# A change to a kernel

A Trainium2 kernel in Tile. Each change is traced through the code before it is run; then its result is given, and at the end why.

## The inputs

From the reference program:

~~~python
D_MODEL = 2048
BATCH = 1
SEQ = 1024
DEPTH = 1
D_MIX = D_MODEL
POOL_WIDTH = D_MIX // 2
N_POOL_GROUPS = 4
POOL_GROUP_WIDTH = POOL_WIDTH // N_POOL_GROUPS
POOL_WINDOWS = (2, 4, 8, 16)
ATTN_WIDTH = D_MIX - POOL_WIDTH
HEAD_DIM = 128
N_HEADS = ATTN_WIDTH // HEAD_DIM
N_KV_HEADS = 2
HEAD_GROUP = N_HEADS // N_KV_HEADS
IDX_HEADS = 16
IDX_DIM = 64
TOPK_MAX = 256
ATTN_BLOCK = 128
N_BUCKETS = 32
MAX_DISTANCE = 128
N_GROUPS = 4
EXPERTS_PER_GROUP = 8
N_EXPERTS = N_GROUPS * EXPERTS_PER_GROUP
TOPK_EXPERTS = 2
D_EXPERT = D_MODEL // 4
MOE_BLOCK = 128
EPS = 1e-6
NEG_INF = -1e30
P_IN = (POOL_WIDTH + N_HEADS * HEAD_DIM + 2 * N_KV_HEADS * HEAD_DIM
        + IDX_HEADS * IDX_DIM + IDX_DIM + IDX_HEADS)
kernel_name = "hybrid_pool_dsa_hmoe_block"
_drawn_inputs = setup_inputs
def setup_inputs(seed: int = 0) -> dict:
    key = jax.random.key(seed)
    ks = jax.random.split(key, 20)
    f32 = jnp.float32
    nrm = lambda k, shape, sc: jax.random.normal(k, shape, f32) * sc
    return {
        "x": nrm(ks[0], (BATCH, SEQ, D_MODEL), 1.0),
        "c": nrm(ks[1], (BATCH, D_MODEL), 1.0),
        "w_ada": nrm(ks[2], (DEPTH, D_MODEL, 6 * D_MODEL), 0.5 * D_MODEL ** -0.5),
        "b_ada": nrm(ks[3], (DEPTH, 6 * D_MODEL), 0.02),
        "g_mix": 1.0 + nrm(ks[4], (DEPTH, D_MODEL), 0.05),
        "w_in": nrm(ks[5], (DEPTH, D_MODEL, P_IN), D_MODEL ** -0.5),
        "w_pool": nrm(ks[6], (DEPTH, N_POOL_GROUPS, POOL_GROUP_WIDTH, POOL_GROUP_WIDTH), POOL_GROUP_WIDTH ** -0.5),
        "pool_scale": 1.0 + nrm(ks[7], (DEPTH, POOL_WIDTH), 0.1),
        "rel_bias": nrm(ks[8], (N_BUCKETS, N_HEADS), 0.5),
        "w_out": nrm(ks[9], (DEPTH, D_MIX, D_MODEL), D_MIX ** -0.5),
        "g_ffn": 1.0 + nrm(ks[10], (DEPTH, D_MODEL), 0.05),
        "w_group": nrm(ks[11], (DEPTH, D_MODEL, N_GROUPS), D_MODEL ** -0.5),
        "b_group": nrm(ks[12], (DEPTH, N_GROUPS), 0.01),
        "w_router": nrm(ks[13], (DEPTH, D_MODEL, N_EXPERTS), D_MODEL ** -0.5),
        "b_router": nrm(ks[14], (DEPTH, N_EXPERTS), 0.01),
        "w_gate": nrm(ks[15], (DEPTH, N_EXPERTS, D_MODEL, D_EXPERT), D_MODEL ** -0.5),
        "w_up": nrm(ks[16], (DEPTH, N_EXPERTS, D_MODEL, D_EXPERT), D_MODEL ** -0.5),
        "w_down": nrm(ks[17], (DEPTH, N_EXPERTS, D_EXPERT, D_MODEL), D_EXPERT ** -0.5),
        "g_final": 1.0 + nrm(ks[18], (D_MODEL,), 0.05),
    }
def setup_inputs(seed=0):
    import zlib
    import numpy as np
    out = dict(_drawn_inputs(seed))
    spreads = {}
    factors = {'g_mix': 3.957, 'rel_bias': 4.409, 'g_ffn': 3.101, 'b_group': 8.0, 'b_router': 8.0}
    for name, (base, spread) in spreads.items():
        noise = np.random.default_rng([zlib.crc32(name.encode()), seed]).standard_normal(out[name].shape)
        drawn = base * np.exp(spread * noise) if base else spread * noise
        out[name] = __import__('jax').numpy.asarray(drawn.astype(out[name].dtype))
    for name, factor in factors.items():
        out[name] = (out[name] * factor).astype(out[name].dtype)
    return out
~~~

## The kernel

This version passes the check below. Parts that the changes do not touch are left out, as marked.

~~~python
import math
from collections import deque
from contextlib import ExitStack
import concourse.bass as bass
import concourse.tile as tile
from concourse import mybir
from concourse._compat import with_exitstack
F32 = mybir.dt.float32
F32R = mybir.dt.float32r
BF16 = mybir.dt.bfloat16
I32 = mybir.dt.int32
AF = mybir.ActivationFunctionType
OP = mybir.AluOpType
AX = mybir.AxisListType
PSUM = bass.MemoryType.PSUM
DRAM = bass.MemoryType.DRAM
P = 128
D = 2048
KT = D // P
# ... lines 20 to 25 stand in the diff
DE = 512
EPS = 1e-6
NEG = -1e30
GONE = -3e38
C_U, C_Q, C_K, C_V, C_QI, C_KI = 0, 1024, 2048, 2304, 2560, 3584
WIN = (2, 4, 8, 16)
def t5_steps():
    out, nxt = [], 1
    for rel in range(16, 129):
        b = int(math.log(rel / 16) / math.log(8) * 16 + 1e-9)
        while nxt <= b and nxt <= 15:
            out.append(rel)
            nxt += 1
    return out
class Later:
    def __init__(self):
        self.q = deque()
    def add(self, cost, fn):
        self.q.append((cost, fn))
    def pump(self, ns):
        while self.q and ns > 0:
            c, fn = self.q.popleft()
            fn()
            if not isinstance(c, tuple):
                ns -= c
# ... lines 51 to 53 left out
    def drain(self):
        while self.q:
            self.q.popleft()[1]()
@with_exitstack
def hybrid_block(ctx, tc, x, c, w_ada, b_ada, g_mix, w_in, w_pool, pool_scale, rel_bias, w_out,
                 g_ffn, w_group, b_group, w_router, b_router, w_gate, w_up, w_down, g_final, out,
# ... lines 60 to 62 left out
    w_ada, b_ada, g_mix, w_in = w_ada[0], b_ada[0], g_mix[0], w_in[0]
    w_pool, pool_scale, w_out, g_ffn = w_pool[0], pool_scale[0], w_out[0], g_ffn[0]
    w_group, b_group, w_router, b_router = w_group[0], b_group[0], w_router[0], b_router[0]
    w_gate, w_up, w_down = w_gate[0], w_up[0], w_down[0]
    dbg = dbg or {}
    dram = ctx.enter_context(tc.tile_pool(name="dram", bufs=1, space=DRAM))
    def scratch(name, shape):
        return dbg[name] if name in dbg else dram.tile(shape, F32, name=name)
    qT_d = scratch("qT_d", [1024, S])
    yT_d = scratch("yT_d", [1024, S])
    oT_d = scratch("oT_d", [1024, S])
    kT_d = scratch("kT_d", [256, S])
# ... lines 75 to 80 stand in the diff
    rt = ctx.enter_context(tc.tile_pool(name="rt", bufs=1, side="right"))
    psum = ctx.enter_context(tc.tile_pool(name="psum", bufs=1, space=PSUM))
    def mm_ps():
        return psum.tile([P, 512], F32, name="mm", bufs=4)
    def tr_ps():
        return psum.tile([P, 512], F32, name="tr", bufs=4)
    def split(hi, lo, src):
        nc.scalar.copy(hi, src)
        nc.vector.tensor_sub(lo, src, hi.bitcast(F32))
    def mm3(o, a, b, first, last):
        nc.tensor.matmul(o, a[0], b[0], start=first, stop=False)
        nc.tensor.matmul(o, a[0], b[1], start=False, stop=False)
        nc.tensor.matmul(o, a[1], b[0], start=False, stop=last)
    ident = cst.tile([P, P], F32, name="ident")
    before = cst.tile([P, P], BF16, name="before")
    onesb = cst.tile([P, P], BF16, name="onesb")
    nc.vector.memset(onesb, 1.0)
    ones = cst.tile([P, 32], F32, name="ones")
    nc.vector.memset(ones, 1.0)
    pid = cst.tile([P, 1], F32, name="pid")
    nc.gpsimd.iota(pid, pattern=[[0, 1]], base=0, channel_multiplier=1,
                   allow_small_or_imprecise_dtypes=True)
# ... lines 103 to 111 left out
    cs = cst.tile([P, KT], F32, name="cs")
# ... lines 113 to 115 left out
    w_ada_v = w_ada.rearrange("(p k) n -> p k n", k=KT)
    a1 = cst.tile([P, KT], F32, name="a1")
    s1 = cst.tile([P, KT], F32, name="s1")
    psc = cst.tile([P, 8], F32, name="psc")
    later = Later()
    rows = Later()
    keep = ctx.enter_context(ExitStack())
    with ExitStack() as es:
        hp = es.enter_context(tc.tile_pool(name="hp", bufs=1))
        hTh = [hp.tile([P, S], F32R, name=f"hTh{k}") for k in range(KT)]
        xnT = [[hp.tile([P, 2, HT], F32, name="xnT", tag="ring", bufs=KT) for hf in range(2)] for k in range(KT // 2)]
        hTl = [[None, None] for _ in range(KT // 2)]
        def hl(k, hf):
            return hTl[k // 2][hf][:, k % 2, :]
        ev = es.enter_context(tc.tile_pool(name="ev", bufs=4))
        wst = es.enter_context(tc.tile_pool(name="wst", bufs=2))
        sm = es.enter_context(tc.tile_pool(name="sm", bufs=3))
        jp = wst.tile([P, P], I32, name="jp", tag="wraw")
        nc.gpsimd.iota(jp, pattern=[[1, P]], base=0, channel_multiplier=-1)
        nc.vector.tensor_scalar(ident, jp, 0.0, None, op0=OP.is_equal)
        nc.vector.tensor_scalar(before, jp, 0.0, None, op0=OP.is_gt)
        def evt():
            return ev.tile([P, 528], F32, name="ev")
        with ExitStack() as e0:
            st0 = e0.enter_context(tc.tile_pool(name="st0", bufs=1))
# ... lines 141 to 146 left out
            for t in range(NB):
# ... lines 148 to 159 left out
                for k2 in range(KT // 2):
# ... lines 161 to 164 left out
                    dst = xnT[k2][hf][:, :, tc_ * P:(tc_ + 1) * P]
# ... lines 166 to 180 left out
            for cw in (512, 512, 512, 256, 256):
# ... lines 182 to 185 left out
                for part in range(2):
                    c0 = (2048 if part == 0 else 0) + j0
                    pa = tr_ps()
                    for k0 in range(0, KT, kc):
                        wt = st0.tile([P, kc, cw], F32, name="wt", tag="wa", bufs=5)
# ... lines 191 to 204 left out
                nc.vector.scalar_tensor_tensor(a1[:, ks], t1[:, :nk], 1.0, gmx[:, ks], op0=OP.add, op1=OP.mult)
                nc.vector.tensor_add(s1[:, ks], cols[:, 4:4 + nk], bsh[:, ks])
                for k2 in range(k_done // 2, (k_done + nk) // 2):
                    for hf in range(2):
                        tk = slice(hf * HT, (hf + 1) * HT)
                        hs = []
                        for j in range(2):
                            k = k2 * 2 + j
                            h = evt()[:, :HT]
                            nc.vector.tensor_scalar(h, xnT[k2][hf][:, j, :], a1[:, k:k + 1], s1[:, k:k + 1],
                                                    op0=OP.mult, op1=OP.add)
                            hs.append(h)
                        hTl[k2][hf] = hp.tile([P, 2, HT], F32R, name="hTl", tag="ring", bufs=KT)
                        for j in range(2):
# ... lines 219 to 263 stand in the diff
            hi = wst.tile([P, nk, w], F32R, name="whi")
# ... lines 265 to 272 stand in the diff
                    tk = slice(hf * HT, (hf + 1) * HT)
# ... lines 274 to 281 stand in the diff
            def it():
                m8 = p2.tile([P, 8], F32, name="m8", bufs=2)
                nc.vector.max(m8, sc[b])
                nc.vector.match_replace(sc[b], m8, sc[b], GONE)
            def fin():
                nc.vector.tensor_scalar(sc[b], sc[b], -2e38, NEG, op0=OP.is_gt, op1=OP.mult)
            for _ in range(32):
# ... lines 289 to 296 stand in the diff
                nc.vector.memset(raw[:, :, 80:], 0.0)
                nc.sync.dma_start(raw[:, :, :80],
                                  w_in[k0 * P:(k0 + 8) * P, C_KI:C_KI + 80].rearrange("(k p) n -> p k n", p=P))
                hi = wst.tile([P, 8, P], F32R, name="whi")
                lo = wst.tile([P, 8, P], F32R, name="wlo")
                split(hi, lo, raw)
                for hf in range(2):
                    tk = slice(hf * HT, (hf + 1) * HT)
# ... lines 305 to 311 stand in the diff
                nc.scalar.copy(khs[64:128, tk], khs[0:64, tk].bitcast(F32))
                nc.scalar.copy(kls[64:128, tk], kls[0:64, tk].bitcast(F32))
                wr = evt()
                nc.scalar.mul(wr[0:16, :512], ps[hf][64:80, :], 1.0 / 32.0)
                pw = tr_ps()
# ... lines 317 to 395 stand in the diff
            nc.sync.dma_start(rb, rel_bias)
            nc.sync.dma_start(r31, bass.AP(tensor=rel_bias.tensor, offset=rel_bias.offset + 31 * NH,
                                           ap=[[0, 32], [1, NH]]))
            nc.gpsimd.iota(rl, pattern=[[-1, 384]], base=255, channel_multiplier=0,
                           allow_small_or_imprecise_dtypes=True)
            nc.vector.tensor_scalar(rl, rl, 0.0, None, op0=OP.max)
            nc.vector.tensor_scalar(bk, rl, 16.0, None, op0=OP.min)
            for th in t5_steps():
                nc.vector.scalar_tensor_tensor(bk, rl, float(th), bk, op0=OP.is_ge, op1=OP.add)
            nc.vector.tensor_scalar(bk, bk, pid[:32, :], None, op0=OP.is_equal)
            nc.vector.tensor_sub(rb, rb, r31)
            for h in range(NH):
                pb = tr_ps()
                nc.tensor.matmul(pb[:, :384], rb[:, h:h + 1].to_broadcast([32, P]), bk, start=True, stop=True)
# ... lines 410 to 445 stand in the diff
                            nc.gpsimd.iota(cn, pattern=[[1, 16]], base=1, channel_multiplier=0,
                                           allow_small_or_imprecise_dtypes=True)
# ... lines 448 to 467 stand in the diff
            nc.sync.dma_start(dbg["sc"][b * P:(b + 1) * P, :(b + 1) * P], sc[b])
        keep.close()
        return
    wo1 = ctx.enter_context(ExitStack())
    wp1 = wo1.enter_context(tc.tile_pool(name="wo1", bufs=1, reuse_waits="tile"))
    def out_chunk(k0, n4):
        raw = wp1.tile([P, 2, 512], F32, name="oraw", bufs=3)
        nc.sync.dma_start(raw, w_out[k0 * P:(k0 + 2) * P, n4 * 512:(n4 + 1) * 512].rearrange("(k p) n -> p k n", p=P))
        hi = wp1.tile([P, 2, 512], F32R, name="ohi", bufs=2)
        lo = wp1.tile([P, 2, 512], F32R, name="olo", bufs=2)
        split(hi, lo, raw)
        return hi, lo
    def load_mix(hf, k, pool):
        src = yT_d if k < 8 else oT_d
        mf = wp1.tile([P, HT], F32, name="mf", bufs=2)
        nc.sync.dma_start(mf, src[(k % 8) * P:(k % 8 + 1) * P, hf * HT:(hf + 1) * HT])
        h = pool.tile([P, HT], F32R, name=f"mh{k}")
        l = pool.tile([P, HT], F32R, name=f"ml{k}")
        split(h, l, mf)
        return h, l
    mix0 = {}
    with ExitStack() as es:
        at = es.enter_context(tc.tile_pool(name="at", bufs=1, reuse_waits="tile"))
        kTh = at.tile([P, 2, S], F32R, name="kTh")
        kTl = at.tile([P, 2, S], F32R, name="kTl")
        vh = at.tile([P, NB, 256], F32R, name="vh")
        vl = at.tile([P, NB, 256], F32R, name="vl")
        tb = at.tile([P, NH, 256], F32, name="tb")
# ... lines 496 to 505 stand in the diff
        def load_q(b):
            qf = at.tile([P, NH, P], F32, name="qf", bufs=1)
            qh = at.tile([P, NH, P], F32R, name="qh", bufs=2)
            ql = at.tile([P, NH, P], F32R, name="ql", bufs=2)
            nc.sync.dma_start(qf, qT_d[:, b * P:(b + 1) * P].rearrange("(h p) t -> p h t", p=P))
            split(qh, ql, qf)
            qs[b] = (qh, ql)
        def probs(b, g):
            later.drain_to(("topk", b))
# ... lines 515 to 517 left out
            pr = []
            for hh in range(4):
                h = g * 4 + hh
                mt = at.tile([P, 256], F32, name="mt", bufs=2)
                nc.gpsimd.tensor_add(mt[:, :n - n0], sc[b][:, n0:], tb[:, h, 256 - (n - n0):])
                L = at.tile([P, S], F32, name="L", bufs=8)
# ... lines 524 to 526 left out
                for c0 in range(0, n, 512):
                    w = min(512, n - c0)
                    ps = mm_ps()
# ... lines 530 to 543 left out
                else:
                    nc.vector.tensor_scalar_mul(L[:, :n], L[:, :n], st[:, 2:3])
                pr.append(L)
            return pr
        def weigh(b, g, pr):
            po = tr_ps()
            for s_ in range(b + 1):
                pt = tr_ps()
                for hh in range(4):
                    nc.tensor.transpose(pt[:, hh * P:(hh + 1) * P], pr[hh][:, s_ * P:(s_ + 1) * P], ident)
                ph = at.tile([P, 512], F32R, name="pTh", bufs=2)
                pl_ = at.tile([P, 512], F32R, name="pTl", bufs=2)
                split(ph, pl_, pt)
                gs = slice(g * P, (g + 1) * P)
                mm3(po, (vh[:, s_, gs], vl[:, s_, gs]), (ph, pl_), s_ == 0, s_ == b)
            oe = at.tile([P, 512], F32, name="oe", bufs=2)
# ... lines 560 to 565 stand in the diff
        load_kv(0)
        for h in range(NH):
            nc.sync.dma_start(tb[:, h, :], bass.AP(tensor=tb_d.tensor, offset=tb_d.offset + h * P * 384 + 127,
                                                   ap=[[383, P], [1, 256]]))
        for b, g in order:
            if g == 0 and b + 1 < NB:
                load_q(b + 1)
            if g == 0 and b == 1:
                load_kv(1)
# ... lines 575 to 580 stand in the diff
    keep.close()
    if dbg.get("stop") == "at":
        return
    def row_bc(t, src):
        nc.sync.dma_start(t, bass.AP(tensor=src.tensor, offset=src.offset, ap=[[0, P], [1, src.shape[-1]]]))
    oh = rt.tile([P, 2, NB, NE], F32, name="oh")
    gt = rt.tile([P, 2, NB], F32, name="gt")
    rk = rt.tile([P, 2, NB], F32, name="rk")
    cnt = rt.tile([P, NE], F32, name="cnt")
    sidx = rt.tile([P, NE], I32, name="sidx")
    sgat = rt.tile([P, NE], F32, name="sgat")
    with ExitStack() as es:
        wo = es.enter_context(tc.tile_pool(name="wo", bufs=1, reuse_waits="tile"))
        slot = wo.tile([P, P], F32, name="slot")
        nc.gpsimd.iota(slot, pattern=[[1, P]], base=0, channel_multiplier=0, allow_small_or_imprecise_dtypes=True)
# ... lines 596 to 614 stand in the diff
            nc.vector.tensor_reduce(tmp[:, n:n + 1], tmp[:, :n], axis=AX.X, op=OP.max)
            nc.vector.tensor_scalar(dst, tmp[:, :n], tmp[:, n:n + 1], None, op0=OP.is_equal)
# ... lines 617 to 623 stand in the diff
            g2 = wo.tile([P, D], F32, name="rw", bufs=2)
            row_bc(g2, g_ffn)
            nc.vector.scalar_tensor_tensor(a2, a2, 1.0, g2, op0=OP.add, op1=OP.mult)
        def router(t):
            rs = slice(t * P, (t + 1) * P)
            x1 = x1s.pop(t)
            nc.sync.dma_start(ya_d[rs, :], x1)
            ss = wo.tile([P, 2], F32, name="ss2", bufs=2)
            nc.vector.tensor_reduce(ss[:, 0:1], ssq[t], axis=AX.X, op=OP.add)
            rstd(ss[:, 1:2], ss[:, 0:1])
            h2 = wo.tile([P, D], F32, name="rw", bufs=2)
            hT = wo.tile([P, KT, P], F32, name="h2T", bufs=1)
# ... lines 636 to 642 stand in the diff
                    nc.tensor.transpose(pt[:, j * P:(j + 1) * P], h2[:, k * P:(k + 1) * P], ident)
                nc.scalar.copy(hT[:, k4 * 4:k4 * 4 + 4, :], pt.rearrange("p (a b) -> p a b", b=P))
            nc.sync.dma_start(h2_d[rs, :], h2)
            pl = tr_ps()
            for k in range(KT):
                nc.tensor.matmul(pl[:, :36], hT[:, k, :], wr[:, k, :], start=(k == 0), stop=(k == KT - 1))
            lg = wo.tile([P, 36], F32, name="lg", bufs=2)
            nc.vector.tensor_add(lg, pl[:, :36], br)
            if "lg" in dbg:
                nc.sync.dma_start(dbg["lg"][t * P:(t + 1) * P, :], lg)
            tm = wo.tile([P, NE + 1], F32, name="tm", bufs=2)
            o4 = wo.tile([P, 4], F32, name="o4", bufs=2)
            m = wo.tile([P, 8], F32, name="m", bufs=2)
            ex = wo.tile([P, 4], F32, name="ex", bufs=2)
            em = wo.tile([P, NE], F32, name="em", bufs=2)
            first_max(o4, lg[:, :4], tm, m[:, 0:1], 4)
            nc.vector.tensor_scalar(m[:, 1:2], m[:, 0:1], -1.0, None, op0=OP.mult)
            nc.scalar.activation(ex, lg[:, :4], AF.Exp, bias=m[:, 1:2], scale=1.0, accum_out=m[:, 2:3])
            nc.vector.tensor_scalar(o4, o4, 1.0, -NEG, op0=OP.subtract, op1=OP.mult)
            nc.vector.tensor_tensor(em.rearrange("p (g e) -> p g e", g=NG), lg[:, 4:].rearrange("p (g e) -> p g e", g=NG),
                                    o4[:, :, None].to_broadcast([P, NG, 8]), op=OP.add)
            first_max(oh[:, 0, t, :], em, tm, m[:, 3:4], NE)
            nc.vector.scalar_tensor_tensor(em, oh[:, 0, t, :], GONE, em, op0=OP.mult, op1=OP.add)
            first_max(oh[:, 1, t, :], em, tm, m[:, 4:5], NE)
            nc.vector.tensor_sub(m[:, 5:6], m[:, 4:5], m[:, 3:4])
            nc.scalar.activation(m[:, 5:6], m[:, 5:6], AF.Exp)
            nc.vector.scalar_tensor_tensor(m[:, 6:7], m[:, 5:6], 1.0, m[:, 2:3], op0=OP.add, op1=OP.mult)
            nc.vector.reciprocal(gt[:, 0, t:t + 1], m[:, 6:7])
# ... lines 671 to 681 stand in the diff
                        tt = slice(t * P, (t + 1) * P)
# ... lines 683 to 693 stand in the diff
                    ps = banks[n4]
                    accum(ps, n4, 8, KT)
                else:
                    ps = [mm_ps() for _ in range(4)]
                    accum(ps, n4, 0, KT)
                for t in range(4):
# ... lines 700 to 714 stand in the diff
        ptb = mm_ps()
        for t in range(NB):
            ab = wo.tile([P, NE], BF16, name=f"ab{t}")
            nc.vector.tensor_add(ab, oh[:, 0, t, :], oh[:, 1, t, :])
            av.append(ab)
            pp = tr_ps()
# ... lines 721 to 723 left out
            tok = wo.tile([P, 1], F32, name="tok", bufs=2)
            nc.vector.tensor_scalar(tok, pid, float(t * P - S), None, op0=OP.add)
            for j in range(2):
                scr = wo.tile([P, NE], F32, name="scr", bufs=2)
                nc.vector.scalar_tensor_tensor(scr, pp[:, :NE], 1.0, oh[:, j, t, :], op0=OP.mult, op1=OP.mult,
# ... lines 729 to 744 left out
        nc.vector.tensor_scalar(dmp, dmp, pid, float(S), op0=OP.mult, op1=OP.add)
# ... lines 746 to 751 left out
    def gather(mo, idx, fill=False):
# ... lines 753 to 769 left out
    def chunk(mo, src):
        raw = mo.tile([P, 4, 512], F32, name="raw", bufs=4)
        nc.sync.dma_start(raw, src)
        hi = mo.tile([P, 4, 512], F32R, name="hi", bufs=4)
        lo = mo.tile([P, 4, 512], F32R, name="lo", bufs=4)
        split(hi, lo, raw)
        return hi, lo
    def expert(mo, gt2, xh, xl, wg, wu, wd, idx, gate, nxt=None):
        pgu = []
        for w in (wg, wu):
            ps = mm_ps()
            for k0 in range(0, KT, 4):
                hi, lo = chunk(mo, w[k0 * P:(k0 + 4) * P, :].rearrange("(k p) n -> p k n", p=P))
# ... lines 783 to 798 left out
        py = [mm_ps() for _ in range(4)]
        for k in range(4):
            hi, lo = chunk(mo, wd[k * P:(k + 1) * P, :].rearrange("p (a n) -> p a n", n=512))
# ... lines 802 to 804 left out
        for n4 in range(4):
            ns = slice(n4 * 512, (n4 + 1) * 512)
# ... lines 807 to 810 left out
    with ExitStack() as es:
        mo = es.enter_context(tc.tile_pool(name="mo", bufs=1, reuse_waits="tile"))
# ... lines 813 to 818 left out
        for e in range(NE):
            nxt = (lambda e=e: gather(mo, sidx[:, e + 1:e + 2])) if e + 1 < NE else None
            xe = expert(mo, gt2, *xe, w_gate[e], w_up[e], w_down[e], sidx[:, e:e + 1], sgat[:, e:e + 1], nxt)
    NOV = 16
    with ExitStack() as es:
        ov = es.enter_context(tc.tile_pool(name="ov", bufs=1, reuse_waits="tile"))
        slot = ov.tile([P, P], F32, name="slot")
        nc.gpsimd.iota(slot, pattern=[[1, P]], base=0, channel_multiplier=0, allow_small_or_imprecise_dtypes=True)
        nb = ov.tile([P, NE], F32, name="nb")
        nc.vector.tensor_scalar(nb, cnt, float(P), None, op0=OP.is_gt)
# ... lines 829 to 845 left out
        nc.gpsimd.iota(ei, pattern=[[1, NE]], base=0, channel_multiplier=0, allow_small_or_imprecise_dtypes=True)
        nc.gpsimd.iota(od, pattern=[[1, NOV]], base=0, channel_multiplier=0, allow_small_or_imprecise_dtypes=True)
# ... lines 848 to 853 left out
        nc.vector.tensor_scalar(oj, oj, 1.0, float(P), op0=OP.add, op1=OP.mult)
# ... lines 855 to 857 left out
        with tc.For_i(0, nov, 1) as it:
            with ExitStack() as e2:
                lp = e2.enter_context(tc.tile_pool(name="lp", bufs=1))
# ... lines 861 to 884 left out
                ix = lp.tile([P, 1], I32, name="oix")
# ... lines 886 to 894 left out
    with ExitStack() as es:
        fn = es.enter_context(tc.tile_pool(name="fn", bufs=1, reuse_waits="tile"))
        gf = fn.tile([P, D], F32, name="gf")
        row_bc(gf, g_final)
        for t in range(NB):
            rows = slice(t * P, (t + 1) * P)
# ... lines 901 to 911 left out
def kernel(**inputs):
# ... lines 913 to 919 left out
    for name in _INS:
        a = _np.ascontiguousarray(inputs[name])
        arrays[f"in_{name}_dram"] = a
        args.append(nc.dram_tensor(f"in_{name}_dram", a.shape, _mybir.dt.from_np(a.dtype), kind="ExternalInput").ap())
    for i, (shape, dtype) in enumerate(_OUTS):
        dt = _mybir.dt.from_np(_np.dtype(dtype))
        args.append(nc.dram_tensor(f"out_{i}_dram", shape, dt, kind="ExternalOutput").ap())
# ... lines 927 to 930 left out
~~~

## The check

Each version is built for the chip and then run in the instruction-level simulator with its race detector on. The run must end, and the outputs must be finite and agree with the reference within bounds. A version can fail by a data race, a semaphore race, a deadlock, NaN or inf, wrong values, a read of memory that it has not written, or a refusal by the build. The simulator fills memory that was never written with NaN and refuses most reads of bytes that still belong to an earlier tile. Tile gives a tile its slot at its first write; tiles of one tag take their slots in the order in which the code first writes them, while other ready work may be reordered; a deadlock over slots is found when the kernel is built.

## Change 1, to the kernel above

~~~diff
--- before.py
+++ after.py
@@ -20,6 +20,7 @@
 S = 1024
 HT = 512
 NB = S // P
+PUMP, PUMP2 = 4, 12
 NH = 8
 NE = 32
 NG = 4
@@ -75,6 +76,7 @@
     v_d = scratch("v_d", [S, 256])
     tb_d = scratch("tb_d", [NH, P * 384])
     row_d = scratch("row_d", [4, D])
+    acc_d = scratch("acc_d", [4 * P, D])
     h2_d = scratch("h2_d", [S, D])
     ya_d = scratch("ya_d", [S + P, D])
     cst = ctx.enter_context(tc.tile_pool(name="cst", bufs=1))
@@ -219,45 +221,39 @@
                             split(hTh[k2 * 2 + j][:, tk], hTl[k2][hf][:, j, :], hs[j])
                 k_done += nk
         p2 = keep.enter_context(tc.tile_pool(name="p2", bufs=1, side="right", reuse_waits="tile"))
-        khs = p2.tile([P, S], F32R, name="khs")
-        kls = p2.tile([P, S], F32R, name="kls")
-        wi = p2.tile([P, NB, 16], F32, name="wi")
         sc = [p2.tile([P, (b + 1) * P], F32, name=f"sc{b}") for b in range(NB)]
-        def ada_row(queue, pool, r, tmp, cost):
-            acc = {}
-            def step(n4, k):
-                c0 = (r + 2) * D + n4 * 512
-                if k == 0:
-                    acc["a"] = pool.tile([P, 512], F32, name="adacc", bufs=2)
-                wt = pool.tile([P, 512], F32, name="adw", bufs=2)
-                nc.scalar.dma_start(wt, w_ada_v[:, k, c0:c0 + 512])
-                if k == 0:
-                    nc.scalar.mul(acc["a"], wt, cs[:, 0:1])
-                else:
-                    pr = pool.tile([P, 512], F32, name="adp", bufs=2)
-                    nc.scalar.mul(pr, wt, cs[:, k:k + 1])
-                    nc.gpsimd.tensor_add(acc["a"], acc["a"], pr)
-            def fin(n4, a):
-                c0 = (r + 2) * D + n4 * 512
-                pa = tr_ps()
-                nc.tensor.matmul(pa[:32, :], ones, a, start=True, stop=True)
-                ro, br = tmp(), tmp()
-                nc.sync.dma_start(br[0:1, :512], b_ada[c0:c0 + 512].rearrange("(o n) -> o n", o=1))
-                nc.vector.tensor_add(ro[0:1, :512], pa[0:1, :], br[0:1, :512])
-                nc.sync.dma_start(row_d[r:r + 1, n4 * 512:(n4 + 1) * 512], ro[0:1, :512])
-            hold = {}
-            def run(n4, k):
-                step(n4, k)
-                if k == KT - 1:
-                    hold[n4] = acc["a"]
-            def run_fin(n4):
-                fin(n4, hold.pop(n4))
-            for n4 in range(4):
-                for k in range(KT):
-                    queue.add(cost, lambda n4=n4, k=k: run(n4, k))
-                    if n4 and k == 11:
-                        queue.add(0, lambda n4=n4: run_fin(n4 - 1))
-            queue.add(0, lambda: run_fin(3))
+        ad = es.enter_context(tc.tile_pool(name="ad", bufs=1, reuse_waits="tile"))
+        W = 256
+        steps = [(r, n, k) for r in range(4) for n in range(D // W) for k in range(KT)]
+        adw, adp, acc = {}, {}, {}
+        def ada_load(i):
+            r, n, k = steps[i]
+            adw[i] = ad.tile([P, W], F32, name="adw", bufs=3)
+            tc.keep_in_program_order(
+                nc.sync.dma_start(adw[i], w_ada_v[:, k, (r + 2) * D + n * W:(r + 2) * D + (n + 1) * W]))
+        def ada_mul(i):
+            r, n, k = steps[i]
+            if k == 0:
+                acc[r, n] = ad.tile([P, W], F32, name="adacc", bufs=2)
+                dst = acc[r, n]
+            else:
+                dst = adp[i] = ad.tile([P, W], F32, name="adp", bufs=3)
+            nc.scalar.mul(dst, adw.pop(i), cs[:, k:k + 1])
+        def ada_add(i):
+            r, n, k = steps[i]
+            if k:
+                nc.gpsimd.tensor_add(acc[r, n], acc[r, n], adp.pop(i))
+            if k == KT - 1:
+                nc.sync.dma_start(acc_d[r * P:(r + 1) * P, n * W:(n + 1) * W], acc.pop((r, n)))
+        def ada(i):
+            if i < len(steps):
+                ada_load(i)
+            if 0 <= i - 2 < len(steps):
+                ada_mul(i - 2)
+            if 0 <= i - 4 < len(steps):
+                ada_add(i - 4)
+        for i in range(len(steps) + 4):
+            rows.add(1, lambda i=i: ada(i))
         def load_w(col0, k0, nk, w):
             raw = wst.tile([P, nk, w], F32, name="wraw")
             nc.sync.dma_start(raw, w_in[k0 * P:(k0 + nk) * P, col0:col0 + w].rearrange("(k p) n -> p k n", p=P))
@@ -265,8 +261,9 @@
             lo = wst.tile([P, nk, w], F32R, name="wlo")
             split(hi, lo, raw)
             return hi, lo
-        def col(col0):
+        def col(col0, per_chunk, fill=()):
             ps = [mm_ps(), mm_ps()]
+            done = 0
             for k0 in range(0, KT, 8):
                 hi, lo = load_w(col0, k0, 8, P)
                 for hf in range(2):
@@ -274,8 +271,12 @@
                     for k in range(8):
                         mm3(ps[hf], (hi[:, k, :], lo[:, k, :]), (hTh[k0 + k][:, tk], hl(k0 + k, hf)),
                             k0 + k == 0, k0 + k == KT - 1)
+                        at = k0 // 8 * 16 + hf * 8 + k + 1
+                        while done < len(fill) * at // 32:
+                            fill[done]()
+                            done += 1
                 later.pump(7000)
-                rows.pump(8)
+                rows.pump(per_chunk)
             return ps
         def topk(b):
             n = (b + 1) * P
@@ -289,8 +290,12 @@
                 later.add(2 * (n + 60) / 0.96, it)
             later.add(n / 1.9 + 60, fin)
             later.add(("topk", b), lambda: None)
-        with ExitStack() as e1:
+        e1 = ExitStack()
+        with e1:
             ix = e1.enter_context(tc.tile_pool(name="ix", bufs=1, reuse_waits="tile"))
+            khs = ix.tile([P, S], F32R, name="khs")
+            kls = ix.tile([P, S], F32R, name="kls")
+            wi = ix.tile([P, NB, 16], F32, name="wi")
             ps = [mm_ps(), mm_ps()]
             for k0 in range(0, KT, 8):
                 raw = wst.tile([P, 8, P], F32, name="wraw")
@@ -305,7 +310,7 @@
                     for k in range(8):
                         mm3(ps[hf], (hi[:, k, :], lo[:, k, :]), (hTh[k0 + k][:, tk], hl(k0 + k, hf)),
                             k0 + k == 0, k0 + k == KT - 1)
-            nxt = col(C_QI)
+            nxt = col(C_QI, PUMP)
             for hf in range(2):
                 tk = slice(hf * HT, (hf + 1) * HT)
                 split(khs[0:64, tk], kls[0:64, tk], ps[hf][0:64, :])
@@ -317,79 +322,6 @@
                 for t in range(4):
                     nc.tensor.transpose(pw[:, t * 16:(t + 1) * 16], wr[0:16, t * P:(t + 1) * P], ident[:16, :16])
                 nc.vector.tensor_copy(wi[:, hf * 4:hf * 4 + 4, :], pw[:, :64].rearrange("p (a b) -> p a b", b=16))
-            for m in range(8):
-                ps = nxt
-                for a in range(2):
-                    h = m * 2 + a
-                    r0 = a * 64
-                    hs, ls = slice(r0, r0 + 64), slice(64 - r0, 128 - r0)
-                    for hf in range(2):
-                        pq = ps[hf]
-                        stk = ix.tile([P, HT], F32R, name="stk", bufs=2)
-                        nc.scalar.copy(stk[hs, :], pq[hs, :])
-                        nc.vector.tensor_sub(stk[ls, :], pq[hs, :], stk[hs, :].bitcast(F32))
-                        for t in range(4):
-                            b = hf * 4 + t
-                            n = (b + 1) * P
-                            for c0 in range(0, n, 512):
-                                w = min(512, n - c0)
-                                pd = tr_ps()
-                                nc.tensor.matmul(pd[:, :w], stk[:, t * P:(t + 1) * P], khs[:, c0:c0 + w],
-                                                 start=True, stop=False)
-                                nc.tensor.matmul(pd[:, :w], stk[:, t * P:(t + 1) * P], kls[:, c0:c0 + w],
-                                                 start=False, stop=True)
-                                rl = evt()
-                                nc.scalar.activation(rl[:, :w], pd[:, :w], AF.Relu)
-                                if h == 0:
-                                    nc.vector.tensor_scalar_mul(sc[b][:, c0:c0 + w], rl[:, :w], wi[:, b, 0:1])
-                                else:
-                                    nc.vector.scalar_tensor_tensor(
-                                        sc[b][:, c0:c0 + w], rl[:, :w], wi[:, b, h:h + 1],
-                                        sc[b][:, c0:c0 + w], op0=OP.mult, op1=OP.add)
-                if m < 7:
-                    nxt = col(C_QI + (m + 1) * P)
-            for b in range(NB):
-                dg = sc[b][:, b * P:(b + 1) * P]
-                nc.gpsimd.affine_select(dg, dg, pattern=[[-1, P]], compare_op=OP.is_ge, fill=NEG,
-                                        base=0, channel_multiplier=1)
-                if b >= 2:
-                    topk(b)
-                else:
-                    nc.vector.tensor_scalar(sc[b], sc[b], -1e29, NEG, op0=OP.is_lt, op1=OP.mult)
-            for r in (0, 1, 2):
-                ada_row(rows, ix, r, evt, 1)
-            for h in range(NH):
-                ps = col(C_Q + h * P)
-                for hf in range(2):
-                    e = evt()
-                    nc.scalar.mul(e[:, :HT], ps[hf], float(P) ** -0.5)
-                    nc.sync.dma_start(qT_d[h * P:(h + 1) * P, hf * HT:(hf + 1) * HT], e[:, :HT])
-            for g in range(2):
-                ps = col(C_K + g * P)
-                for hf in range(2):
-                    e = evt()
-                    nc.scalar.copy(e[:, :HT], ps[hf])
-                    nc.sync.dma_start(kT_d[g * P:(g + 1) * P, hf * HT:(hf + 1) * HT], e[:, :HT])
-            for hf in range(2):
-                ps = [mm_ps() for _ in range(4)]
-                for k0 in range(0, KT, 4):
-                    hi, lo = load_w(C_V, k0, 4, 256)
-                    for t in range(4):
-                        ts = slice(hf * HT + t * P, hf * HT + (t + 1) * P)
-                        for k in range(4):
-                            mm3(ps[t][:, :256], (hTh[k0 + k][:, ts], hl(k0 + k, hf)[:, t * P:(t + 1) * P]),
-                                (hi[:, k, :], lo[:, k, :]),
-                                k0 + k == 0, k0 + k == KT - 1)
-                    later.pump(3700)
-                    rows.pump(4)
-                for t in range(0, 4, 2):
-                    e = evt()
-                    for i in range(2):
-                        nc.scalar.copy(e[:, i * 256:(i + 1) * 256], ps[t + i][:, :256])
-                    r0 = hf * HT + t * P
-                    nc.sync.dma_start(v_d[r0:r0 + 256, :].rearrange("(a p) n -> p a n", p=P),
-                                      e[:, :512].rearrange("p (a n) -> p a n", n=256))
-            rows.drain()
             bk, rl = evt()[:32, :384], evt()[:32, :384]
             rb = ix.tile([32, NH], F32, name="rb")
             r31 = ix.tile([32, NH], F32, name="r31")
@@ -410,36 +342,127 @@
                 e = evt()
                 nc.scalar.copy(e[:, :384], pb[:, :384])
                 nc.sync.dma_start(tb_d[h].rearrange("(q j) -> q j", j=384), e[:, :384])
+            def score(m, ps):
+                held = {}
+                def stack(a, hf):
+                    r0 = a * 64
+                    hs, ls = slice(r0, r0 + 64), slice(64 - r0, 128 - r0)
+                    stk = held[a, hf] = ix.tile([P, HT], F32R, name="stk", bufs=4)
+                    nc.scalar.copy(stk[hs, :], ps[hf][hs, :])
+                    nc.vector.tensor_sub(stk[ls, :], ps[hf][hs, :], stk[hs, :].bitcast(F32))
+                def piece(a, b, c0, w):
+                    h, tt = m * 2 + a, slice(b % 4 * P, (b % 4 + 1) * P)
+                    stk = held[a, b // 4]
+                    pd = tr_ps()
+                    nc.tensor.matmul(pd[:, :w], stk[:, tt], khs[:, c0:c0 + w], start=True, stop=False)
+                    nc.tensor.matmul(pd[:, :w], stk[:, tt], kls[:, c0:c0 + w], start=False, stop=True)
+                    rl = evt()
+                    nc.scalar.activation(rl[:, :w], pd[:, :w], AF.Relu)
+                    if h == 0:
+                        nc.vector.tensor_scalar_mul(sc[b][:, c0:c0 + w], rl[:, :w], wi[:, b, 0:1])
+                    else:
+                        nc.vector.scalar_tensor_tensor(sc[b][:, c0:c0 + w], rl[:, :w], wi[:, b, h:h + 1],
+                                                       sc[b][:, c0:c0 + w], op0=OP.mult, op1=OP.add)
+                todo = []
+                for a in range(2):
+                    for hf in range(2):
+                        lead = [lambda a=a, hf=hf: stack(a, hf)]
+                        at = max(0, len(todo) - 3)
+                        todo[at:at] = lead
+                        for b in range(hf * 4, hf * 4 + 4):
+                            for c0 in range(0, (b + 1) * P, 512):
+                                todo.append(lambda a=a, b=b, c0=c0: piece(a, b, c0, min(512, (b + 1) * P - c0)))
+                return todo
+            for m in range(8):
+                fill = score(m, nxt)
+                if m < 7:
+                    nxt = col(C_QI + (m + 1) * P, PUMP, fill)
+                else:
+                    for f in fill:
+                        f()
+            for b in range(NB):
+                dg = sc[b][:, b * P:(b + 1) * P]
+                nc.gpsimd.affine_select(dg, dg, pattern=[[-1, P]], compare_op=OP.is_ge, fill=NEG,
+                                        base=0, channel_multiplier=1)
+                if b >= 2:
+                    topk(b)
+                else:
+                    nc.vector.tensor_scalar(sc[b], sc[b], -1e29, NEG, op0=OP.is_lt, op1=OP.mult)
         with ExitStack() as e1:
             pl = e1.enter_context(tc.tile_pool(name="pl", bufs=1, reuse_waits="tile"))
-            for g in (3, 2, 1, 0):
+            def query(h):
+                ps = col(C_Q + h * P, PUMP2)
+                for hf in range(2):
+                    e = evt()
+                    nc.scalar.mul(e[:, :HT], ps[hf], float(P) ** -0.5)
+                    nc.sync.dma_start(qT_d[h * P:(h + 1) * P, hf * HT:(hf + 1) * HT], e[:, :HT])
+            def key(g):
+                ps = col(C_K + g * P, PUMP2)
+                for hf in range(2):
+                    e = evt()
+                    nc.scalar.copy(e[:, :HT], ps[hf])
+                    nc.sync.dma_start(kT_d[g * P:(g + 1) * P, hf * HT:(hf + 1) * HT], e[:, :HT])
+            def value(hf):
+                ps = [mm_ps() for _ in range(4)]
+                for k0 in range(0, KT, 4):
+                    hi, lo = load_w(C_V, k0, 4, 256)
+                    for t in range(4):
+                        ts = slice(hf * HT + t * P, hf * HT + (t + 1) * P)
+                        for k in range(4):
+                            mm3(ps[t][:, :256], (hTh[k0 + k][:, ts], hl(k0 + k, hf)[:, t * P:(t + 1) * P]),
+                                (hi[:, k, :], lo[:, k, :]), k0 + k == 0, k0 + k == KT - 1)
+                    later.pump(3500)
+                    rows.pump(PUMP2 // 2)
+                for t in range(0, 4, 2):
+                    e = evt()
+                    for i in range(2):
+                        nc.scalar.copy(e[:, i * 256:(i + 1) * 256], ps[t + i][:, :256])
+                    r0 = hf * HT + t * P
+                    nc.sync.dma_start(v_d[r0:r0 + 256, :].rearrange("(a p) n -> p a n", p=P),
+                                      e[:, :512].rearrange("p (a n) -> p a n", n=256))
+            def pool(g, between):
                 w = WIN[g]
-                ps = [col(C_U + g * 256 + i * P) for i in range(2)]
+                ps = [col(C_U + g * 256 + i * P, PUMP2) for i in range(2)]
                 wp = evt()[:, :512].rearrange("p (k n) -> p k n", k=2)
                 wph = pl.tile([P, 2, 256], F32R, name="wph")
                 wpl = pl.tile([P, 2, 256], F32R, name="wpl")
                 nc.sync.dma_start(wp, w_pool[g].rearrange("(k p) n -> p k n", p=P))
                 split(wph, wpl, wp)
+                zs = [None, None]
                 for hf in range(2):
                     tk = slice(hf * HT, (hf + 1) * HT)
-                    ph = []
+                    us = []
                     for i in range(2):
-                        u = pl.tile([P, 16 + HT], F32, name="u", bufs=2)
+                        uh = pl.tile([P, HT], F32R, name=f"uh{i}")
+                        ul = pl.tile([P, HT], F32R, name=f"ul{i}")
+                        split(uh, ul, ps[i][hf])
+                        us.append((uh, ul))
+                    if between:
+                        between.pop(0)()
+                    for i in range(2):
+                        py = tr_ps()
+                        for k in range(2):
+                            ds_ = slice(i * P, (i + 1) * P)
+                            mm3(py, (wph[:, k, ds_], wpl[:, k, ds_]), us[k], k == 0, k == 1)
+                        m = g * 2 + i
+                        z = pl.tile([P, 16 + HT], F32, name=f"z{i}")
                         if hf == 0:
-                            nc.gpsimd.memset(u[:, :16], 0.0)
+                            nc.gpsimd.memset(z[:, :16], 0.0)
                         else:
-                            nc.vector.tensor_copy(u[:, :16], ps[i][0][:, HT - 16:])
-                        nc.scalar.copy(u[:, 16:], ps[i][hf])
-                        s0 = u
-                        d = 1
+                            nc.gpsimd.tensor_copy(z[:, :16], zs[i])
+                        nc.scalar.mul(z[:, 16:], py, psc[:, m:m + 1])
+                        if hf == 0:
+                            zs[i] = pl.tile([P, 16], F32, name=f"zh{i}")
+                            nc.gpsimd.tensor_copy(zs[i], z[:, HT:])
+                        s0, d = z, 1
                         while d < w:
                             sn = evt()
                             l0 = 16 - w + 2 * d
                             nc.gpsimd.tensor_add(sn[:, l0:], s0[:, l0:], s0[:, l0 - d:16 + HT - d])
                             s0 = sn
                             d *= 2
-                        pf = evt()[:, :HT]
-                        nc.vector.scalar_tensor_tensor(pf, s0[:, 16:], 1.0 / w, u[:, 16:], op0=OP.mult,
+                        e = evt()[:, :HT]
+                        nc.vector.scalar_tensor_tensor(e, s0[:, 16:], 1.0 / w, z[:, 16:], op0=OP.mult,
                                                        op1=OP.subtract)
                         if hf == 0:
                             cn = sm.tile([P, 16], F32, name="cn")
@@ -448,20 +471,17 @@
                             nc.vector.tensor_scalar(cn, cn, float(w), None, op0=OP.min)
                             nc.vector.reciprocal(cn, cn)
                             nc.vector.tensor_mul(cn, cn, s0[:, 16:32])
-                            nc.vector.tensor_sub(pf[:, :16], cn, u[:, 16:32])
-                        pfh = pl.tile([P, HT], F32R, name=f"pfh{i}")
-                        pfl = pl.tile([P, HT], F32R, name=f"pfl{i}")
-                        split(pfh, pfl, pf)
-                        ph.append((pfh, pfl))
-                    for i in range(2):
-                        py = tr_ps()
-                        for k in range(2):
-                            ds_ = slice(i * P, (i + 1) * P)
-                            mm3(py, (wph[:, k, ds_], wpl[:, k, ds_]), ph[k], k == 0, k == 1)
-                        e = evt()[:, :HT]
-                        m = g * 2 + i
-                        nc.scalar.mul(e, py, psc[:, m:m + 1])
+                            nc.vector.tensor_sub(e[:, :16], cn, z[:, 16:32])
                         nc.sync.dma_start(yT_d[m * P:(m + 1) * P, tk], e)
+            key(0)
+            value(0)
+            value(1)
+            pool(3, [lambda: query(0), lambda: query(1)])
+            pool(2, [lambda: query(2), lambda: query(3)])
+            pool(1, [lambda: query(4), lambda: query(5)])
+            pool(0, [lambda: query(6), lambda: query(7)])
+            key(1)
+            rows.drain()
     if dbg.get("stop") == "ip":
         later.drain()
         for b in range(NB):
@@ -496,10 +516,10 @@
         def load_kv(hf):
             cs_ = slice(hf * HT, (hf + 1) * HT)
             ts = slice(hf * 4, hf * 4 + 4)
-            kf = at.tile([P, 2, HT], F32, name="kf", tag="qf", bufs=1)
+            kf = at.tile([P, 2, HT], F32, name="kf", tag="L", bufs=8)
             nc.sync.dma_start(kf, kT_d[:, cs_].rearrange("(g p) t -> p g t", p=P))
             split(kTh[:, :, cs_], kTl[:, :, cs_], kf)
-            vf = at.tile([P, 4, 256], F32, name="vf", tag="qf", bufs=1)
+            vf = at.tile([P, 4, 256], F32, name="vf", tag="L", bufs=8)
             nc.sync.dma_start(vf, v_d[cs_, :].rearrange("(t p) n -> p t n", p=P))
             split(vh[:, ts, :], vl[:, ts, :], vf)
         qs = {}
@@ -560,6 +580,19 @@
             nc.scalar.copy(oe, po)
             nc.sync.dma_start(oT_d[g * 512:(g + 1) * 512, b * P:(b + 1) * P].rearrange("(h p) t -> p h t", p=P),
                               oe.rearrange("p (h t) -> p h t", t=P))
+        def row(r):
+            for n2 in range(2):
+                a = at.tile([P, S], F32, name="L", bufs=8)
+                nc.sync.dma_start(a, acc_d[r * P:(r + 1) * P, n2 * S:(n2 + 1) * S])
+                ro = at.tile([P, S], F32, name="L", bufs=8)
+                c0 = (r + 2) * D + n2 * S
+                nc.sync.dma_start(ro[0:1, :], b_ada[c0:c0 + S].rearrange("(o n) -> o n", o=1))
+                for i in range(2):
+                    ns = slice(i * 512, (i + 1) * 512)
+                    pa = tr_ps()
+                    nc.tensor.matmul(pa[:32, :], ones, a[:, ns], start=True, stop=True)
+                    nc.vector.tensor_add(ro[0:1, ns], ro[0:1, ns], pa[0:1, :])
+                nc.sync.dma_start(row_d[r:r + 1, n2 * S:(n2 + 1) * S], ro[0:1, :])
         order = [(b, g) for b in range(NB) for g in range(2)]
         prev = None
         load_q(0)
@@ -575,6 +608,8 @@
             pr = probs(b, g)
             if prev:
                 weigh(*prev)
+            if g == 1 and b < 4:
+                row(b)
             later.pump(8000)
             prev = (b, g, pr)
         weigh(*prev)
@@ -596,19 +631,10 @@
         gt1 = wo.tile([P, D], F32, name="gt1")
         a2 = wo.tile([P, D], F32, name="a2")
         sh2 = wo.tile([P, D], F32, name="sh2")
-        row_bc(gt1, row_d[0])
         wr = wo.tile([P, KT, 36], F32, name="wr")
         br = wo.tile([P, 36], F32, name="br")
-        nc.sync.dma_start(wr[:, :, :4], w_group.rearrange("(k p) n -> p k n", p=P))
-        nc.sync.dma_start(wr[:, :, 4:], w_router.rearrange("(k p) n -> p k n", p=P))
-        row_bc(br[:, :4], b_group)
-        row_bc(br[:, 4:], b_router)
         nm = wo.tile([P, NE], F32, name="nm")
         nc.gpsimd.iota(nm, pattern=[[-1, NE]], base=NE, channel_multiplier=0, allow_small_or_imprecise_dtypes=True)
-        zt = wo.tile([P, 512], F32, name="we", bufs=3)
-        nc.vector.memset(zt, 0.0)
-        for n4 in range(4):
-            nc.sync.dma_start(ya_d[S:, n4 * 512:(n4 + 1) * 512], zt)
         def first_max(dst, val, tmp, m, n):
             nc.vector.tensor_reduce(m, val, axis=AX.X, op=OP.max)
             nc.vector.scalar_tensor_tensor(tmp[:, :n], val, m, nm[:, NE - n:], op0=OP.is_equal, op1=OP.mult)
@@ -617,7 +643,6 @@
         x1s, ssq = {}, {}
         def wot():
             return wo.tile([P, 512], F32, name="we", bufs=3)
-        ada_row(rows, wo, 3, wot, 1)
         def mod_rows():
             row_bc(sh2, row_d[1])
             row_bc(a2, row_d[2])
@@ -636,7 +661,7 @@
             for k4 in range(4):
                 ns = slice(k4 * 512, (k4 + 1) * 512)
                 nc.vector.scalar_tensor_tensor(h2[:, ns], x1[:, ns], ss[:, 1:2], a2[:, ns], op0=OP.mult, op1=OP.mult)
-                nc.vector.tensor_add(h2[:, ns], h2[:, ns], sh2[:, ns])
+                nc.gpsimd.tensor_add(h2[:, ns], h2[:, ns], sh2[:, ns])
                 pt = tr_ps()
                 for j in range(4):
                     k = k4 * 4 + j
@@ -671,11 +696,9 @@
             nc.vector.tensor_mul(gt[:, 1, t:t + 1], gt[:, 0, t:t + 1], m[:, 5:6])
         for hf in range(2):
             mix = [load_mix(hf, k, wp1 if k < 8 else wo) for k in range(KT)]
-            for t in range(hf * 4, hf * 4 + 4):
-                x1s[t] = wo.tile([P, D], F32, name="x1", bufs=4)
-                nc.sync.dma_start(x1s[t], x[t * P:(t + 1) * P, :])
-                ssq[t] = wo.tile([P, 4], F32, name="ssq", bufs=8)
             def accum(ps, n4, k_from, k_to):
+                if k_to == KT:
+                    k_to -= 4
                 for k0 in range(k_from, k_to, 2):
                     hi, lo = out_chunk(k0, n4)
                     for t in range(4):
@@ -683,11 +706,23 @@
                         for k in (k0, k0 + 1):
                             mm3(ps[t], (mix[k][0][:, tt], mix[k][1][:, tt]), (hi[:, k - k0, :], lo[:, k - k0, :]),
                                 k == 0, k == KT - 1)
-                    if hf == 1:
-                        rows.pump(2)
+                if k_to == KT - 4:
+                    cks = [out_chunk(k0, n4) for k0 in (KT - 4, KT - 2)]
+                    for t in range(4):
+                        tt = slice(t * P, (t + 1) * P)
+                        for k in range(KT - 4, KT):
+                            hi, lo = cks[(k - KT + 4) // 2]
+                            mm3(ps[t], (mix[k][0][:, tt], mix[k][1][:, tt]), (hi[:, k % 2, :], lo[:, k % 2, :]),
+                                False, k == KT - 1)
             banks = [[(tr_ps if n4 % 2 else mm_ps)() for _ in range(4)] for n4 in range(2 if hf == 0 else 0)]
             for n4 in range(len(banks)):
                 accum(banks[n4], n4, 0, 8)
+                if n4 == 0:
+                    row_bc(gt1, row_d[0])
+            for t in range(hf * 4, hf * 4 + 4):
+                x1s[t] = wo.tile([P, D], F32, name="x1", bufs=4)
+                nc.sync.dma_start(x1s[t], x[t * P:(t + 1) * P, :])
+                ssq[t] = wo.tile([P, 4], F32, name="ssq", bufs=8)
             for n4 in range(4):
                 ns = slice(n4 * 512, (n4 + 1) * 512)
                 if n4 < len(banks):
@@ -700,15 +735,23 @@
                     T = hf * 4 + t
                     e = wo.tile([P, 512], F32, name="we", bufs=3)
                     nc.vector.tensor_mul(e, ps[t], gt1[:, ns])
-                    nc.gpsimd.tensor_add(x1s[T][:, ns], x1s[T][:, ns], e)
+                    (nc.vector if T > 3 and n4 == 3 else nc.gpsimd).tensor_add(x1s[T][:, ns], x1s[T][:, ns], e)
                     e2_ = wo.tile([P, 512], F32, name="we", bufs=3)
                     nc.scalar.activation(e2_, x1s[T][:, ns], AF.Square, accum_out=ssq[T][:, n4:n4 + 1])
                 if hf == 1 and n4 < 1:
                     mod_rows()
                     for t in range(4):
                         router(t)
+            if hf == 0:
+                zt = wo.tile([P, 512], F32, name="we", bufs=3)
+                nc.vector.memset(zt, 0.0)
+                for n4 in range(4):
+                    nc.sync.dma_start(ya_d[S:, n4 * 512:(n4 + 1) * 512], zt)
+                nc.sync.dma_start(wr[:, :, :4], w_group.rearrange("(k p) n -> p k n", p=P))
+                nc.sync.dma_start(wr[:, :, 4:], w_router.rearrange("(k p) n -> p k n", p=P))
+                row_bc(br[:, :4], b_group)
+                row_bc(br[:, 4:], b_router)
             if hf == 1:
-                rows.drain()
                 for t in range(4, 8):
                     router(t)
         av = []
~~~

### Trace

1. Hunks in order.
 - Constants `PUMP, PUMP2 = 4, 12`; DRAM tile `acc_d` [512, 2048].
 - `ada_row` becomes the pipeline `ada_load/ada_mul/ada_add` in pool `ad` (tags `adw` 3, `adp` 3, `adacc` 2). `khs`, `kls`, `wi` move from `p2` to `ix`.
 - `col` gains a pump count and `fill`.
 - The bias table moves before the scores. The scores become `score`, with `stk` bufs=4.
 - q/k/v move into `query/key/value` under pool `pl`. `pool` multiplies by `w_pool` before windowing.
 - `kf`, `vf` move to tag `L`. `row(r)` uses `L` and a `tr` bank.
 - Output projection: loads move, `accum` splits off its last four k, and some adds change engine.

2. Is `acc_d` written whole and under the right name? `steps` has 4*8*16 = 512 entries, and 516 calls are queued. Pumps: seven score columns plus the first give 8*2*4 = 64; key(0) 24; values 2*4*6 = 48; eight pool columns, eight queries and key(1) 17*24 = 408. That is 544, and `rows.drain()` follows anyway. Blocks r*128 by n*256 cover [512, 2048]. `row` reads r*128, n2*1024, written earlier to the same tracked DRAM tile.

3. Do the `ad` slots suffice? Call i=0 loads 0. Call 2 loads 2 and multiplies 0: adw 0, 1, 2 live, three slots. Load 3 takes the slot of 0, whose read is earlier in the program. At call 19, mul(17) makes adp 17 while 16 starts a new `adacc` and 15 is added in the same call: adp 15 and 17 are live. In mid-run three are live, since `ada_add(i - 4)` follows the mul. `adacc` has old and new together for two calls, two slots. Call 515 adds 511 and stores. Every wait points to earlier work, even with the loads held in program order on sync. The name `tc.keep_in_program_order` has no definition in the printed lines, so the builder's support stays unseen.

4. Space: old `p2` share 4096+4096+512, old `ix` stk 4096, adw/adacc/adp 12288, rb/r31 64: 25152 bytes. New: ad 3072+3072+2048 = 8192; ix 8192+512+8192+64 = 16960; sum 25152. `pl`: wph/wpl 4096, uh/ul 8192, z 4224, zh 128 = 16640, below ix. The peak does not grow.

5. Do the interleaved scores keep banks and order? `score(m, nxt)` binds the old two `mm` banks; `col` takes two more, total four. The list per a has 1+4+1+8 = 14 entries, 28 in all. With a=0, hf=1 the stack goes to index 2; a=1, hf=0 to index 11; a=1, hf=1 to index 16; each is ahead of its own pieces. `len(fill) * at // 32` at `at`=1 is 0, at 16 is 14, at 32 is 28, so all run. The h=0 pieces precede h=1 for every `sc[b]` region, so the overwrite by `tensor_scalar_mul` comes first. Four `stk` tiles match bufs=4, each written in both halves (`hs`, `ls`). The open `mm` groups and the `tr` groups are in different banks, so `start=True` on `tr` clears no `mm` bits: the Trainium skill's PSUM page confines the clear to the bank written.

6. Is the bias table harmed by moving? `bk`, `rl`, `e` are `ev` tiles, bufs=4: two held plus copies coming and going, slots taken from the free ones. `pid` is written early. The `rl` inside `piece` is local.

7. Can `pool` run short of `mm` banks? Two cols take four. The split at hf=0 reads `ps[0][0]` and `ps[1][0]`, freeing two; `query` takes two. At hf=1 the other two are read before `between.pop(0)()`. It closes. Single-slot `uh`/`ul` at hf=1 wait only on hf=0 matmuls, all earlier.

8. Is the reordered pooling the same function? The windowed mean minus identity is linear along tokens; the matrix and `psc` act on channels, so they commute. z[:, :16] is 0 at hf=0; `zs[i]` copies z[:, 512:528], the last 16 tokens, before hf=1 rewrites z. For w=16: d=1 starts at column 2 and reads from 1; d=8 starts at 16 and reads from 8, which the d=4 step wrote (it starts at 8). For w=2 the start is 16, reading 15. The first 16 tokens use count min(t+1, w) and subtract z. Splitting the PSUM source gives VectorE one PSUM input, which the Trainium skill's PSUM page allows. GpSimd touches only `z`, `zs`, `sn` and `cn`, all SBUF. At most three `ev` tiles are live in the chain. Rounding moves a little; three-term products keep it small.

9. Can tag `L` deadlock? `probs` adds 4 while the previous 4 live: 8. `weigh(*prev)` frees 4; `row` then uses at most 4, each released by its own store or matmul. At b=1 `kf`, `vf` take two of the four free and release after their splits, before `probs(1,0)` needs four. All fit; shapes are 4096 bytes each.

10. `row` values: n2=0,1 and i=0,1 cover 2048 columns. `ro[0:1]` gets the bias by DMA, then adds pa[0:1]. Rows 0..3 are written at b=0..3, before `row_bc(gt1, row_d[0])` and `mod_rows`.

11. `accum(…,0,8)` skips the tail; `(8, KT)` runs k=8..11 then 12..15; `(0, KT)` runs 0..11 then the tail. Chunk index for k=13 is 0 with k%2=1, for k=14 it is 1 with 0. Two chunks live, `ohi`/`olo` bufs=2. Start is only at k=0, stop at 15.

12. `x1` bufs=4: x1s[4] waits for router(0), which the program writes later, after the n4=0 updates. Does router(0) need anything behind x1s[4]? It uses `rw`, `tr` banks, `wr`, `br`, `row_d`, none held by x1s[4]; the `we` tiles stuck behind it are not used by the router. The stalled load lets other ready work pass. The new GpSimd add on `h2`, `sh2` is ready work too. `wr`, `br` and the zero rows of `ya_d` are loaded at the end of hf=0, ahead of every router.

13. Nothing followed to a failure. The riskiest new access is `z` with its 16-column carry, closed by `nc.gpsimd.tensor_copy(zs[i], z[:, HT:])` before the hf=1 rewrite. Next is the `mm` bank reuse by `query`, closed by the split above it. The forecast is a pass, with residual doubt over x1 slot order and the unseen builder call.

Verdict before the run: it passes the check (chance of passing: 80 in 100).

### Result

The version passed the check.

## Why change 1 passed

A near version deadlocked:

~~~text
DeadlockException: Deadlock detected!
Tile z0_5964 (needed by I-5965, InstTensorCopy from kernel.py::452) is waiting for a slot of tag 'z0' (without tag= or offset=, a tile's tag is its name) of pool 'pl' (bufs=1); all of that tag's slots are held by z0_5636.
Tile z1_5985 (needed by I-5986, InstTensorCopy from kernel.py::452) is waiting for a slot of tag 'z1' (without tag= or offset=, a tile's tag is its name) of pool 'pl' (bufs=1); all of that tag's slots are held by z1_5663.
[cut]
~~~

From that version to this one:

~~~diff
--- before.py
+++ after.py
@@ -450,7 +450,9 @@
                             nc.gpsimd.memset(z[:, :16], 0.0)
                         else:
-                            nc.gpsimd.tensor_copy(z[:, :16], zs[i][:, HT:])
+                            nc.gpsimd.tensor_copy(z[:, :16], zs[i])
                         nc.scalar.mul(z[:, 16:], py, psc[:, m:m + 1])
-                        zs[i] = z
+                        if hf == 0:
+                            zs[i] = pl.tile([P, 16], F32, name=f"zh{i}")
+                            nc.gpsimd.tensor_copy(zs[i], z[:, HT:])
                         s0, d = z, 1
                         while d < w:
~~~

The easiest place to break was the 16-column carry from the first half of the tokens to the second in `pool`. Tag `z{i}` has one slot (`pl` has bufs=1). At hf=1 a new `z` is made, and its first write is the carry into `z[:, :16]`. That write gives the new tile its slot, so the old `z` must be released by then.

The passing version copies the last 16 columns out at hf=0 with `nc.gpsimd.tensor_copy(zs[i], z[:, HT:])` into its own tile `zh{i}`. The hf=1 write then reads `zs[i]`, and no reader of the old `z` stands behind the new tile's first write.

The near version kept `zs[i] = z` and wrote `nc.gpsimd.tensor_copy(z[:, :16], zs[i][:, HT:])`. That one instruction needs the new slot and also reads the tile that holds it. The message shows this: z0_5964 is needed by I-5965, an InstTensorCopy, while z0_5636 holds the only slot; z1_5985 with I-5986 is the same. The deciding rule, that a tile takes its slot at its first write, comes from the check's description. The message confirms the one slot per tag.

On a chip. No chip run of this version is shown, and a pass in the simulator leaves that open.

The trace in hindsight. The forecast was right. Steps 8 and 13 decided it: they name the `z` carry and the copy into `zs` before the hf=1 rewrite, though as a matter of values; neither mentions the single slot of `z{i}`.

Step 3 is false in "At call 19, mul(17) makes adp 17 while 16 starts a new `adacc`": mul(16) runs in call 18, so the new `adacc` starts there. Its "old and new together for two calls" is right, since call 19 adds 15 and stores the old one, and both are live in calls 18 and 19.

Step 12 is right in "x1s[4] waits for router(0), which the program writes later": the `x1s[4]` load is written before router(0). That the wait would resolve by reordering was a guess. The pass settles that and the unseen `tc.keep_in_program_order`.

To carry over. When a change carries data between loop trips through a tile of a tag with one slot, check whether the new tile's first write reads the old tile of that tag. If it does, the build deadlocks; a copy into a separately tagged tile made in the earlier trip avoids it.
